# Expert loop of the mixture-of-experts stage: regrouping the per-trip step order and the trip in which the gating step of each expert runs

A Trainium2 kernel in Tile, reviewed for correctness before it was run.

## The reference

~~~python
import jax, jax.numpy as jnp
from jax import lax
import numpy as np
D_MODEL = 1024
BATCH = 1
SEQ = 2048
DEPTH = 1
PLE_DIM = 256
EPS = 1e-6
GM_WIDTH = 512
GM_GROUPS = 8
GM_CHUNK = 128
HG_HEADS = 4
HG_KEY = 128
HG_VAL = 128
HG_CHUNK = 64
HG_KW = HG_HEADS * HG_KEY
HG_VW = HG_HEADS * HG_VAL
IN_SPLITS = [GM_WIDTH, GM_WIDTH, HG_KW, HG_KW, HG_VW, HG_VW, D_MODEL, D_MODEL]
IN_COLS = sum(IN_SPLITS)
N_GROUPS = 4
EXP_PER_GROUP = 8
N_EXPERTS = N_GROUPS * EXP_PER_GROUP
TOP_K = 2
D_EXPERT = 512
MOE_BLOCK = 128
kernel_name = "hybrid_gmlp_hgrn2_hmoe_block"
def rmsnorm(x, g):
    xf = x.astype(jnp.float32)
    y = xf * lax.rsqrt(jnp.mean(xf * xf, axis=-1, keepdims=True) + EPS)
    return y.astype(x.dtype) * g
def layernorm(x, g, b):
    xf = x.astype(jnp.float32)
    mu = jnp.mean(xf, axis=-1, keepdims=True)
    var = jnp.mean(jnp.square(xf - mu), axis=-1, keepdims=True)
    y = (xf - mu) * lax.rsqrt(var + EPS)
    return y.astype(x.dtype) * g + b
def gmlp_branch(u, v, ln_g, ln_b, w_sp, b_sp):
    B, S, _ = u.shape
    n_c = S // GM_CHUNK
    dg = GM_WIDTH // GM_GROUPS
    v = layernorm(v, ln_g, ln_b).reshape(B, n_c, GM_CHUNK, GM_GROUPS, dg)
    mask = jnp.tril(jnp.ones((GM_CHUNK, GM_CHUNK), dtype=bool))
    w = jnp.where(mask[None], w_sp, jnp.zeros_like(w_sp))
    s = jnp.einsum('gts,bcsgd->bctgd', w, v) + b_sp.T[:, :, None]
    return u * s.reshape(B, S, GM_WIDTH)
def hgrn2_branch(q, f_raw, i_in, og, lb, norm_g):
    B, S, _ = q.shape
    C = HG_CHUNK
    n_c = S // C
    dt = q.dtype
    qf = jax.nn.silu(q.astype(jnp.float32)).reshape(B, n_c, C, HG_HEADS, HG_KEY)
    f = lb + (1.0 - lb) * jax.nn.sigmoid(f_raw.astype(jnp.float32))
    log_f = jnp.log(f).reshape(B, n_c, C, HG_HEADS, HG_KEY)
    k = (1.0 - f).reshape(B, n_c, C, HG_HEADS, HG_KEY)
    v = i_in.astype(jnp.float32).reshape(B, n_c, C, HG_HEADS, HG_VAL)
    b = jnp.cumsum(log_f, axis=2)
    b_last = b[:, :, -1:]
    q_dec = qf * jnp.exp(b)
    k_inv = k * jnp.exp(-b)
    k_end = k * jnp.exp(b_last - b)
    mask = jnp.tril(jnp.ones((C, C), dtype=bool))
    att = jnp.einsum('bcthk,bcshk->bchts', q_dec, k_inv)
    att = jnp.where(mask, att, jnp.zeros_like(att))
    o_intra = jnp.einsum('bchts,bcshv->bcthv', att, v)
    dS = jnp.einsum('bcshk,bcshv->bchkv', k_end, v)
    decay = jnp.exp(b_last[:, :, 0])
    def step(s_prev, inp):
        dec, ds = inp
        return dec[..., None] * s_prev + ds, s_prev
    s0 = jnp.zeros((B, HG_HEADS, HG_KEY, HG_VAL), jnp.float32)
    _, s_starts = lax.scan(step, s0, (jnp.moveaxis(decay, 1, 0), jnp.moveaxis(dS, 1, 0)))
    o_inter = jnp.einsum('bcthk,cbhkv->bcthv', q_dec, s_starts)
    o = (o_intra + o_inter).reshape(B, S, HG_HEADS, HG_VAL)
    o = o * lax.rsqrt(jnp.mean(o * o, axis=-1, keepdims=True) + EPS)
    o = o * norm_g.astype(jnp.float32).reshape(HG_HEADS, HG_VAL)
    return o.reshape(B, S, HG_VW).astype(dt) * jax.nn.sigmoid(og)
def hier_moe(h, w_grp, w_exp, w1, w3, w2):
    B, S, D = h.shape
    T = B * S
    xt = h.reshape(T, D)
    grp_logits = (xt @ w_grp).astype(jnp.float32)
    grp_prob = jax.nn.softmax(grp_logits, axis=-1)
    p_g, g_sel = lax.top_k(grp_prob, 1)
    exp_logits = (xt @ w_exp).astype(jnp.float32).reshape(T, N_GROUPS, EXP_PER_GROUP)
    sel_logits = jnp.take_along_axis(exp_logits, g_sel[:, :, None], axis=1)[:, 0]
    top_l, top_e = lax.top_k(sel_logits, TOP_K)
    gate = jax.nn.softmax(top_l, axis=-1) * p_g
    A = T * TOP_K
    eid = (g_sel * EXP_PER_GROUP + top_e).reshape(A)
    tok = jnp.repeat(jnp.arange(T, dtype=jnp.int32), TOP_K)
    wa = gate.reshape(A)
    order = jnp.argsort(eid)
    eid_s, tok_s, w_s = eid[order], tok[order], wa[order]
    counts = jnp.bincount(eid, length=N_EXPERTS)
    padded = ((counts + MOE_BLOCK - 1) // MOE_BLOCK) * MOE_BLOCK
    pad_end = jnp.cumsum(padded)
    pad_start = pad_end - padded
    start = jnp.cumsum(counts) - counts
    rank = jnp.arange(A, dtype=jnp.int32) - start[eid_s]
    dest = pad_start[eid_s] + rank
    n_blk = -(-A // MOE_BLOCK) + N_EXPERTS
    P = n_blk * MOE_BLOCK
    buf = jnp.zeros((P, D), xt.dtype).at[dest].set(xt[tok_s])
    blk_start = jnp.arange(n_blk, dtype=jnp.int32) * MOE_BLOCK
    blk_e = jnp.minimum(jnp.searchsorted(pad_end, blk_start, side='right'), N_EXPERTS - 1)
    def expert_block(args):
        xb, e = args
        return (jax.nn.silu(xb @ w1[e]) * (xb @ w3[e])) @ w2[e]
    ybuf = lax.map(expert_block, (buf.reshape(n_blk, MOE_BLOCK, D), blk_e)).reshape(P, D)
    contrib = ybuf[dest] * w_s[:, None].astype(xt.dtype)
    out = jax.ops.segment_sum(contrib, tok_s, num_segments=T)
    return out.reshape(B, S, D)
def setup_inputs(seed: int = 0) -> dict:
    key = jax.random.key(seed)
    ks = jax.random.split(key, 24)
    def nrm(k, shape, scale):
        return jax.random.normal(k, shape, jnp.float32) * scale
    def gain(k, shape):
        return 1.0 + 0.05 * jax.random.normal(k, shape, jnp.float32)
    L = DEPTH
    return {
        "x": nrm(ks[0], (BATCH, SEQ, D_MODEL), 1.0),
        "p": nrm(ks[1], (DEPTH, BATCH, SEQ, PLE_DIM), 1.0),
        "g_mix": gain(ks[2], (L, D_MODEL)),
        "w_in": nrm(ks[3], (L, D_MODEL, IN_COLS), D_MODEL ** -0.5),
        "gm_ln_g": gain(ks[4], (L, GM_WIDTH)),
        "gm_ln_b": nrm(ks[5], (L, GM_WIDTH), 0.02),
        "gm_w_sp": nrm(ks[6], (L, GM_GROUPS, GM_CHUNK, GM_CHUNK), 0.1 * GM_CHUNK ** -0.5),
        "gm_b_sp": gain(ks[7], (L, GM_GROUPS, GM_CHUNK)),
        "w_up_a": nrm(ks[8], (L, GM_WIDTH, D_MODEL), GM_WIDTH ** -0.5),
        "hg_lb_param": gain(ks[9], (L + 1, HG_KW)),
        "hg_norm_g": gain(ks[10], (L, HG_VW)),
        "w_up_b": nrm(ks[11], (L, HG_VW, D_MODEL), HG_VW ** -0.5),
        "w_out": nrm(ks[12], (L, D_MODEL, D_MODEL), D_MODEL ** -0.5),
        "g_ffn": gain(ks[13], (L, D_MODEL)),
        "w_grp": nrm(ks[14], (L, D_MODEL, N_GROUPS), D_MODEL ** -0.5),
        "w_exp": nrm(ks[15], (L, D_MODEL, N_EXPERTS), D_MODEL ** -0.5),
        "w1": nrm(ks[16], (L, N_EXPERTS, D_MODEL, D_EXPERT), D_MODEL ** -0.5),
        "w3": nrm(ks[17], (L, N_EXPERTS, D_MODEL, D_EXPERT), D_MODEL ** -0.5),
        "w2": nrm(ks[18], (L, N_EXPERTS, D_EXPERT, D_MODEL), D_EXPERT ** -0.5),
        "g_ple": gain(ks[19], (L, D_MODEL)),
        "w_pg": nrm(ks[20], (L, D_MODEL, D_MODEL), D_MODEL ** -0.5),
        "w_ple": nrm(ks[21], (L, PLE_DIM, D_MODEL), PLE_DIM ** -0.5),
        "g_final": gain(ks[22], (D_MODEL,)),
    }
def reference(x, p, g_mix, w_in, gm_ln_g, gm_ln_b, gm_w_sp, gm_b_sp, w_up_a,
              hg_lb_param, hg_norm_g, w_up_b, w_out, g_ffn, w_grp, w_exp,
              w1, w3, w2, g_ple, w_pg, w_ple, g_final):
    lb_all = jnp.cumsum(jax.nn.softmax(hg_lb_param.astype(jnp.float32), axis=0), axis=0)
    split_idx = [int(s) for s in np.cumsum(IN_SPLITS)[:-1]]
    for i in range(DEPTH):
        h = rmsnorm(x, g_mix[i])
        z = h @ w_in[i]
        u, v, hq, hf, hi, hog, gate_a, gate_b = jnp.split(z, split_idx, axis=-1)
        y_a = gmlp_branch(jax.nn.gelu(u), jax.nn.gelu(v), gm_ln_g[i], gm_ln_b[i], gm_w_sp[i], gm_b_sp[i])
        y_b = hgrn2_branch(hq, hf, hi, hog, lb_all[i], hg_norm_g[i])
        merged = jax.nn.sigmoid(gate_a) * (y_a @ w_up_a[i]) + jax.nn.sigmoid(gate_b) * (y_b @ w_up_b[i])
        x = x + merged @ w_out[i]
        h = rmsnorm(x, g_ffn[i])
        x = x + hier_moe(h, w_grp[i], w_exp[i], w1[i], w3[i], w2[i])
        h = rmsnorm(x, g_ple[i])
        x = x + jax.nn.sigmoid(h @ w_pg[i]) * (p[i] @ w_ple[i])
    return rmsnorm(x, g_final)
_drawn_inputs = setup_inputs
def setup_inputs(seed=0):
    import zlib
    import numpy as np
    out = dict(_drawn_inputs(seed))
    spreads = {}
    factors = {'gm_ln_g': 26.176, 'gm_ln_b': 42.9, 'hg_lb_param': 21.832, 'g_ple': 6.708}
    for name, (base, spread) in spreads.items():
        noise = np.random.default_rng([zlib.crc32(name.encode()), seed]).standard_normal(out[name].shape)
        drawn = base * np.exp(spread * noise) if base else spread * noise
        out[name] = __import__('jax').numpy.asarray(drawn.astype(out[name].dtype))
    for name, factor in factors.items():
        out[name] = (out[name] * factor).astype(out[name].dtype)
    return out
~~~

## The kernel before

This version passed the check below.

Parts that the change does not touch are left out, as marked.

~~~python
from contextlib import ExitStack
import concourse.bass as bass
import concourse.tile as tile
from concourse import mybir
from concourse._compat import with_exitstack
from concourse.masks import make_identity
F32 = mybir.dt.float32
F32R = mybir.dt.float32r
BF16 = mybir.dt.bfloat16
I32 = mybir.dt.int32
U32 = mybir.dt.uint32
U8 = mybir.dt.uint8
AF = mybir.ActivationFunctionType
OP = mybir.AluOpType
AX = mybir.AxisListType
SYNC = mybir.DependencyInfo(mybir.DependencyClass.Sync, mybir.DependencyReason.DATA)
NOSYNC = mybir.DependencyInfo(mybir.DependencyClass.NoSync, mybir.DependencyReason.DATA)
PSUM = bass.MemoryType.PSUM
DRAM = bass.MemoryType.DRAM
T = 2048
D = 1024
KT = D // 128
NT = T // 128
TB = 512
NB = T // TB
MB = TB // 128
GW = 512
HW = 512
NH = 4
PLE = 256
NG = 4
EPG = 8
NE = 32
DE = 512
EPS = 1e-6
BIG = 1e30
GB = 7
RB = 3
UB = 30
SPL = 5
W2B = 8
HGRN = "forget0 R query0 R decay0 og0 R og20 forget1 R att0 query1 state0 decay1 og1 read0 R og21 forget2 R R R norm0 att1 query2 decay2 og2 state1 forget3 read1 R norm1 att2 og22 og3 query3 R state2 decay3 R G og23 att3 G read2 G state3 norm2 G read3 norm3"
PART = "h2 l2 P0 P1 h3 l3 T G P2 B0 X h4 l4 B1 h5 l5 x B2 h6 l6 y B3 h7 l7 P3 P4 Y v0 u0 P5 v1 u1 P6 H0 L0 P7 H1 L1 S"
ORDER = [EPG * g + i for i in range(EPG) for g in (0, 1, 3, 2)]
EARLY = 4
E0 = 0, 0, 2, 2
LASTP = 2
POOLK = 7,
CUTS = 0, 512, 768, 1024
XB = 6
PB = 5
SB = 3
STEPS = "load+30 product+00 add+20 r add+21 r turn+20 product+01 sigmoid-11 squares+20 squares+21 mult-11 r plus-11 r squares-10 squares-11 sigmoid+00 hi+20 hi+21 r r r lo+20 r lo+21 r r mult+00 r plus+00 r store-20"
LAST1 = "product+00 product+01 product+02 sigmoid-11 r r r r r r r r r r r r store-20 mult-11 plus-11 squares-10 squares-11 scale-10 store-10 sigmoid+00 mult+00 plus+00 sigmoid+01 mult+01 plus+01"
LAST2 = "squares-10 gain-10 some-11 part-10 sigmoid-12 mult-12 plus-12 some-12 root-10 ends-10"
PGE = 3
FIRST = "load+00 W3 load+10 load+20 w0 w1 P0 w2 P1 w3 P2 w4 P3 w5 P4 P5 sig P6 add+00 add+01 turn+00 hi+00 lo+00 hi+01 lo+01 P7 w6 w7 product+00 add+10 add+11 turn+10 squares+00 squares+01 squares+10 squares+11 add+20 add+21 both hi+10 lo+10 hi+11 lo+11 product+01 turn+20 sigmoid+00 hi+20 lo+20 hi+21 lo+21 mult+00 plus+00 squares+20 squares+21 load+30 gfin"
POOLG = 3
FILL = "HHHHFFFFFFFFF"
def bcast_rows(ap, n, parts=128):
    return bass.AP(tensor=ap.tensor, offset=ap.offset, ap=[[0, parts], [1, n]])
def token_rows(vec, tv, pgrp):
    vec.tensor_single_scalar(tv, tv, 1, op=OP.arith_shift_right)
    vec.tensor_scalar(tv, tv, 4.0, pgrp, op0=OP.mult, op1=OP.add)
@with_exitstack
def tile_hybrid_block(ctx: ExitStack, tc: tile.TileContext, a, out):
    nc = tc.nc
    vec, act, pool, pe = nc.vector, nc.scalar, nc.gpsimd, nc.tensor
    x = a["x"][0]
    p_in = a["p"][0, 0]
    w_in = a["w_in"][0]
    out_r = out[0]
    const = ctx.enter_context(tc.tile_pool(name="const", bufs=1))
    dram = ctx.enter_context(tc.tile_pool(name="dram", bufs=1, space=DRAM))
    h2_d = dram.tile([T * 4, D // 4], F32, name="h2_d")
    tab_d = dram.tile([(T + 128) * NE, 1], I32, name="tab_d")
    y_d = dram.tile([2 * T, D], F32, name="y_d")
    ple_d = [dram.tile([128, D], F32, name=f"ple_d{m}") for m in range(NT)]
    x1_d = [dram.tile([128, D], F32, name=f"x1_d{m}") for m in range(NT)]
    ps_a = ctx.enter_context(tc.tile_pool(name="ps_a", bufs=4, space=PSUM))
    ps_b = ctx.enter_context(tc.tile_pool(name="ps_b", bufs=4, space=PSUM))
    def mm():
        return ps_a.tile([128, 512], F32, name="pa")
    def px():
        return ps_b.tile([128, 512], F32, name="pb")
    ident = const.tile([128, 128], F32, name="ident")
    make_identity(nc, ident)
    eps = const.tile([128, 1], F32, name="eps")
    vec.memset(eps, EPS)
    gate = const.tile([128, NT, 2], F32, name="gate")
    counts = const.tile([1, NE], I32, name="counts")
    codes = const.tile([1, NG], I32, name="codes")
    gple = const.tile([128, KT], F32, name="gple")
    pgrp = const.tile([128, 1], F32, name="pgrp")
    plowf = const.tile([128, 1], F32, name="plowf")
    junk = const.tile([128, 512], BF16, name="junk")
    def after(ins, first):
        tc.add_manual_dep(ins.ins, first.ins.name, NOSYNC, reason="order on one engine")
    def in_order(done):
        prev = {}
        for ins in nc.cur_bb.bb.instructions[done:]:
            if ins.engine in prev:
                tc.add_manual_dep(ins, prev[ins.engine].name, NOSYNC, reason="order on one engine")
            prev[ins.engine] = ins
    def rsqrt(y, v, tmp, on_pool=False):
        vec.tensor_scalar(y.bitcast(I32), v.bitcast(I32), -0.5, 1597463007.0, op0=OP.mult, op1=OP.add)
        for _ in range(3):
            if on_pool:
                pool.tensor_tensor(tmp, y, y, op=OP.mult)
                pool.tensor_tensor(tmp, tmp, v, op=OP.mult)
                pool.tensor_scalar(tmp, tmp, -0.5, 1.5, op0=OP.mult, op1=OP.add)
                pool.tensor_tensor(y, y, tmp, op=OP.mult)
                continue
            vec.tensor_tensor(tmp, y, y, op=OP.mult)
            vec.scalar_tensor_tensor(tmp, tmp, -0.5, v, op0=OP.mult, op1=OP.mult)
            vec.scalar_tensor_tensor(y, tmp, 1.5, y, op0=OP.add, op1=OP.mult)
    def rms_scale(ss, n, pl, on_pool=False):
        rs = pl.tile([128, n], F32, name="rs")
        tmp = pl.tile([128, n], F32, name="tmp")
        tot = pl.tile([128, n], F32, name="tot")
        vec.tensor_tensor(tot, ss[:, :, 0], ss[:, :, 1], op=OP.add)
        vec.tensor_scalar(tot, tot, 1.0 / D, EPS, op0=OP.mult, op1=OP.add)
        rsqrt(rs, tot, tmp, on_pool)
        return rs
    with ExitStack() as fin, ExitStack() as route_ctx, ExitStack() as moe_ctx:
        mix_ctx = ExitStack()
        t2 = fin.enter_context(tc.tile_pool(name="t2", bufs=1))
        wple = t2.tile([128, 2, D], F32, name="wple")
        pT = t2.tile([128, 2, TB], F32, name="pT")
        pq = route_ctx.enter_context(tc.tile_pool(name="pq", bufs=1))
        mr = route_ctx.enter_context(tc.tile_pool(name="mr", bufs=1))
        rt = route_ctx.enter_context(tc.tile_pool(name="rt", bufs=1))
        sm = route_ctx.enter_context(tc.tile_pool(name="sm", bufs=2))
        wx = route_ctx.enter_context(tc.tile_pool(name="wx", bufs=8))
        r13 = [fin.enter_context(tc.tile_pool(name="r13a", bufs=4, side="right", reuse_waits="tile"))]
        gran = mix_ctx.enter_context(tc.tile_pool(name="gran", bufs=GB, side="right"))
        wraw = mix_ctx.enter_context(tc.tile_pool(name="wraw", bufs=RB, side="right"))
        mc = mix_ctx.enter_context(tc.tile_pool(name="mc", bufs=1, side="right"))
        wk = mix_ctx.enter_context(tc.tile_pool(name="wk", bufs=UB, side="right"))
        C = {}
        def u(name, dt=F32):
            return wk.tile([128, TB], dt, name=name, tag="u")
        def mcols(name, src, n):
            t = mc.tile([128, n], F32, name=name)
            nc.sync.dma_start(t, src.rearrange("(n p) -> p n", p=128))
            return t
        def wgran(src, n2, n3):
            raw = wraw.tile([128, n2, n3], F32, name="wraw", tag="wraw")
            C["gran"] = nc.sync.dma_start(raw, src)
            hi = gran.tile([128, n2, n3], F32R, name="whi", tag="whi")
            lo = gran.tile([128, n2, n3], F32R, name="wlo", tag="wlo")
            n = C["n"] = C.get("n", -1) + 1
            whi = act.activation(hi, raw, AF.Copy)
            wlo = (pool if n < POOLG else vec).tensor_tensor(lo, raw, hi.bitcast(F32), op=OP.subtract)
            if POOLG <= n < POOLG + 3:
                k = min(KT - 1, 2 * (n - POOLG) + 1)
# ... lines 157 to 197 left out
        mc.tile([128, 1024], F32, name="gap")
        def setup_hgrn():
            C["hng"] = mcols("hng", a["hg_norm_g"][0], NH)
            lbp = [mcols(f"lbp{i}", a["hg_lb_param"][i], NH) for i in range(2)]
            lbm = mc.tile([128, NH], F32, name="lbm")
# ... lines 203 to 208 left out
            C["lb"] = lb = mc.tile([128, NH], F32, name="lb")
            vec.tensor_tensor(lb, lbp[0], lbm, op=OP.mult)
            C["oml"] = oml = mc.tile([128, NH], F32, name="oml")
            vec.tensor_scalar(oml, lb, -1.0, 1.0, op0=OP.mult, op1=OP.add)
            C["moml"] = moml = mc.tile([128, NH], F32, name="moml")
            vec.tensor_scalar(moml, oml, -1.0, None, op0=OP.mult)
            ones = mc.tile([128, 128], F32, name="ones")
            vec.memset(ones, 1.0 / 128.0)
            C["ones"] = mc.tile([128, 128], F32R, name="onesr")
            vec.tensor_copy(C["ones"], ones)
            C["cmask"] = cmask = mc.tile([128, TB], F32, name="cmask")
# ... lines 220 to 226 left out
            C["amask"] = amask = mc.tile([128, 4, 128], U8, name="amask")
            vec.tensor_copy(amask, af)
            C["attm"] = [mc.tile([128, 4, 128], F32, name=f"attm{i}") for i in range(2)]
            C["qz"] = [mc.tile([128, TB], F32, name=f"qz{i}") for i in range(2)]
            for i in range(2):
                vec.memset(C["attm"][i], 0.0)
            C["S0"] = [[mc.tile([128, 128], F32, name=f"S0_{h}_{i}") for i in range(2)] for h in range(NH)]
            for h in range(NH):
                vec.memset(C["S0"][h][0], 0.0)
        def setup_gmlp():
            C["lng"] = mcols("lng", a["gm_ln_g"][0], 4)
            C["wspT"] = wspT = mc.tile([128, 8, 128], F32, name="wspT")
# ... lines 239 to 247 left out
            C["gmB"] = gmB = mc.tile([128, 4, 128], F32, name="gmB")
# ... lines 249 to 263 left out
        def setup_route():
            C["gffn"] = gffn = mr.tile([128, D], F32, name="gffn")
            after(nc.sync.dma_start(gffn, bcast_rows(a["g_ffn"][0], D)), C["gran"])
            C["wr"] = wr = mr.tile([128, KT, 100], F32R, name="wr")
# ... lines 268 to 271 left out
            C["gcol"] = gcol = mr.tile([128, KT], F32, name="gcol")
# ... lines 273 to 275 left out
            C["iota32"] = iota32 = mr.tile([128, NE], F32, name="iota32")
            pool.iota(iota32, pattern=[[1, NE]], base=0, channel_multiplier=0, allow_small_or_imprecise_dtypes=True)
            C["wt4"] = wt4 = mr.tile([128, MB, NG], F32, name="wt4")
            pool.iota(wt4, pattern=[[0, MB], [-1, NG]], base=NG, channel_multiplier=0,
                      allow_small_or_imprecise_dtypes=True)
            C["tokval"] = tokval = mr.tile([128, NT, 2], I32, name="tokval")
            pool.iota(tokval, pattern=[[256, NT], [1, 2]], base=0, channel_multiplier=2)
            C["before"] = before = mr.tile([128, 128], BF16, name="before")
# ... lines 284 to 286 left out
            C["onesb"] = onesb = mr.tile([128, 128], BF16, name="onesb")
            vec.memset(onesb, 1.0)
            C["acc"] = acc = mr.tile([128, NE], BF16, name="acc")
            vec.memset(acc, 0.0)
            C["bits"] = bits = mr.tile([1, 3, NE], F32, name="bits")
# ... lines 292 to 294 left out
            pidx = sm.tile([128, 1], I32, name="pidx")
            plow = sm.tile([128, 1], I32, name="plow")
# ... lines 297 to 306 left out
        def load_x(b):
            xs = []
            ss = sm.tile([128, MB, 2], F32, name="ss")
            for m in range(MB):
                r0 = b * TB + m * 128
                hs = []
                for c in range(2):
                    xt = wx.tile([128, TB], F32, name="xt", tag="xt")
# ... lines 315 to 317 left out
                xs.append(hs)
            parts = [((0, 1), rms_scale(ss[:, 0:2], 2, sm)), ((2, 3), rms_scale(ss[:, 2:4], 2, sm))] if b == 0 else \
                [(range(MB), rms_scale(ss, MB, sm))]
            for c in range(2):
# ... lines 322 to 325 left out
        def build_h(xs):
            h = []
            for k in range(KT):
# ... lines 329 to 332 left out
                if k % 2 == 0:
                    t = r13[0].tile([128, 4, TB], F32R, name="h", tag="w13")
# ... lines 335 to 340 left out
        class Head:
# ... lines 342 to 392 left out
            def state(self):
# ... lines 394 to 400 left out
                for c in range(8):
                    dst = sg[c // 4][:, c % 4] if c < 7 else C["S0"][self.h][(self.b + 1) % 2]
                    vec.scalar_tensor_tensor(dst, self.Ss[c], self.eb[:, c * 64 + 63:c * 64 + 64], pd[c % 2][:, c // 2],
                                             op0=OP.mult, op1=OP.add)
# ... lines 405 to 427 left out
        def gmlp(h_t, ya):
# ... lines 429 to 442 left out
            mv = sm.tile([128, MB, 2], F32, name="mv")
            for m in range(MB):
                st = sm.tile([128, 6], F32, name="st")
                vec.bn_stats(st, vt[m])
                vec.bn_aggr(mv[:, m], st)
            vr = sm.tile([128, MB], F32, name="vr")
            vy = sm.tile([128, MB], F32, name="vy")
            vtmp = sm.tile([128, MB], F32, name="vtmp")
# ... lines 451 to 492 left out
        def load_x1(b):
            x1 = []
            for m in range(MB):
                r0 = b * TB + m * 128
                hs = []
                for c in range(2):
                    xr = wx.tile([128, TB], F32, name="x1l", tag="xt") if b + 1 == NB else u("x1")
# ... lines 500 to 503 left out
        def out_proj(b, mg, x1, ss, between):
            for cg in range(4):
# ... lines 506 to 510 left out
                if cg % 2:
                    for m in range(MB):
                        mt = b * MB + m
                        (pool if b + 1 < NB or c == 0 else nc.sync).dma_start(x1_d[mt][:, 512 * c:512 * c + 512], x1[m][c])
                        act.activation(junk, x1[m][c], AF.Square, accum_out=ss[:, m, c:c + 1])
        def column(k, x1, new):
# ... lines 517 to 532 left out
        def router(b, x1, ss, pl, k0, new, new_h):
# ... lines 534 to 551 left out
            for m in range(MB):
                mt = b * MB + m
                hx = new_h()
                for c in range(2):
                    for P in range(2):
                        cs = slice(256 * P, 256 * P + 256)
                        jk = lambda t: t.rearrange("p (j k) -> p j k", k=KT)
                        vec.scalar_tensor_tensor(hx[c][:, cs].rearrange("p (k j) -> p j k", k=KT), jk(x1[m][c][:, cs]),
                                                 rs[:, m:m + 1], jk(C["gffn"][:, 512 * c:512 * c + 512][:, cs]),
                                                 op0=OP.mult, op1=OP.mult)
                    (nc.sync if b + 1 == NB else pool).dma_start(
                        h2_d[mt * 512:(mt + 1) * 512].rearrange("(t P) c -> t P c", P=4)[:, 2 * c:2 * c + 2],
                        hx[c].rearrange("p (P f) -> p P f", P=2))
                yield
        def route(b, pt, rs):
            L = rt.tile([128, MB, 36], F32, name="L")
# ... lines 568 to 570 left out
            gm = rt.tile([128, MB], F32, name="gm")
            vec.tensor_reduce(gm, gl, axis=AX.X, op=OP.max)
            gmb = gm[:, :, None].to_broadcast([128, MB, NG])
            gq = rt.tile([128, MB, NG], F32, name="gq")
            vec.tensor_tensor(gq, gl, gmb, op=OP.is_equal)
            vec.tensor_tensor(gq, gq, C["wt4"], op=OP.mult)
            gw = rt.tile([128, MB], F32, name="gw")
# ... lines 578 to 580 left out
            ep = rt.tile([128, MB, NE], F32, name="ep")
# ... lines 582 to 584 left out
            m8 = rt.tile([128, MB, 8], F32, name="m8")
            i8 = rt.tile([128, MB, 8], U32, name="i8")
# ... lines 587 to 589 left out
            ef = rt.tile([128, MB, 2], F32, name="ef")
            vec.tensor_copy(ef, i8[:, :, 0:2])
            oh = rt.tile([128, MB, 2, NE], F32, name="oh")
# ... lines 593 to 595 left out
            ab = rt.tile([128, MB, NE], BF16, name="ab")
# ... lines 597 to 604 left out
            rk = rt.tile([128, MB, 2], F32, name="rk")
# ... lines 606 to 609 left out
            ad = rt.tile([128, MB, 2], I32, name="ad")
# ... lines 611 to 621 left out
            ge = rt.tile([128, MB, NG], F32, name="ge")
# ... lines 623 to 625 left out
            pg = rt.tile([128, MB], F32, name="pg")
            vec.tensor_reduce(pg, ge, axis=AX.X, op=OP.add)
            vec.reciprocal(pg, pg)
            ed = rt.tile([128, MB], F32, name="ed")
# ... lines 630 to 632 left out
            er = rt.tile([128, MB], F32, name="er")
# ... lines 634 to 643 left out
        def behind_rows(ld):
            for ins in first:
                tc.add_manual_dep(ld.ins, ins.ins.name, SYNC, reason="the rows come first")
        def load_expert(i):
            e = ORDER[i]
            w13, w2 = [], []
            for t in range(4):
                raw = r13[i % 2].tile([128, 2, 2, 512], F32, name="w13r", tag="w13")
# ... lines 652 to 658 left out
            for k in range(4):
                w2.append(rw.tile([128, D], F32, name="w2r", tag="w2", bufs=W2B))
# ... lines 661 to 667 left out
        for b in range(NB):
# ... lines 669 to 677 left out
            gm = gmlp(h_t, ya)
            ro = router(*pend, u, u_pair) if pend else iter(())
            hd = [Head(b, h, it, h_t) for h in range(NH)]
            for step in HGRN.split():
# ... lines 682 to 685 left out
                elif step == "R":
                    next(ro, None)
                else:
                    getattr(hd[int(step[-1])], step[:-1])()
            for _ in ro:
                pass
# ... lines 692 to 698 left out
            else:
                pturn = {1: pT, 2: pq.tile([128, 2, TB], F32, name="pT2"), 3: pT}
                praw = pq.tile([128, MB, PLE], F32, name="praw")
# ... lines 702 to 715 left out
            ss = sm.tile([128, MB, 2], F32, name="ss1")
            parts = []
            def columns(cg):
                if b + 1 == NB:
                    for _ in range(E0[cg]):
                        next(loading)
                    parts.extend(column(k, x1, u) for k in {2: range(4), 3: range(4, 6)}.get(cg, ()))
            out_proj(b, mg, x1, ss, columns)
            pl = mm() if parts else None
            for k, part in enumerate(parts):
                logits(pl, k, part)
# ... lines 727 to 733 left out
        code = sm.tile([1, 3, NG], F32, name="code")
# ... lines 735 to 741 left out
        xe = moe_ctx.enter_context(tc.tile_pool(name="xe", bufs=1, side="right", reuse_waits="tile"))
        rw = moe_ctx.enter_context(tc.tile_pool(name="rw", bufs=1, side="right", reuse_waits="tile"))
        rh_ctx = ExitStack()
        rh = rh_ctx.enter_context(tc.tile_pool(name="rh", bufs=4, side="right", reuse_waits="tile"))
        pgraw = []
        def load_pg(k2, behind=None):
            t = r13[0].tile([128, 2, D], F32, name="pgraw", tag="w13")
# ... lines 749 to 776 left out
        class Expert:
# ... lines 778 to 781 left out
            def fetch(self):
                self.rows = rows = xe.tile([128, 6, 256], F32, name="rows", tag="rows", bufs=2)
# ... lines 784 to 786 left out
            def X(self):
                self.xr = xe.tile([128, KT, 192], F32, name="xr", tag="xr", bufs=2)
                turn_rows(self.xr, self.rows)
            def x(self):
                self.xhi = xl.tile([128, KT, 128], F32R, name="xhi", tag="xhi", bufs=2)
                act.activation(self.xhi, self.xr[:, :, 0:128], AF.Copy)
            def y(self):
                self.xlo = xl.tile([128, KT, 128], F32R, name="xlo", tag="xlo", bufs=2)
                vec.tensor_tensor(self.xlo, self.xr[:, :, 0:128], self.xhi.bitcast(F32), op=OP.subtract)
            def raw(self, k):
                return self.w13[k] if k < KT else self.w2[k - KT].rearrange("p (n c) -> p n c", n=2)
            def hi(self, k):
                t = xe.tile([128, 2, 512], F32R, name="ehi", tag="ehi", bufs=SPL)
                act.activation(t, self.raw(k), AF.Copy)
                self.parts[k] = t, None
            def lo(self, k):
                hi = self.parts[k][0]
                t = xe.tile([128, 2, 512], F32R, name="elo", tag="elo", bufs=SPL)
# ... lines 805 to 814 left out
            def S(self):
                self.g = xl.tile([128, 512], F32, name="g", tag="g", bufs=1)
# ... lines 817 to 822 left out
            def G(self):
                self.ghi = xl.tile([128, 256], F32R, name="ghi", tag="ghi", bufs=1)
                act.activation(self.ghi, self.pt[:, 0:256], AF.Copy)
                self.glo = xl.tile([128, 256], F32R, name="glo", tag="glo", bufs=1)
                vec.tensor_tensor(self.glo, self.pt[:, 0:256], self.ghi.bitcast(F32), op=OP.subtract)
                self.gt = xl.tile([128, 256], F32, name="gt", tag="gt", bufs=1)
                act.activation(self.gt, self.pt[:, 256:512], AF.Copy)
            def B(self, k):
# ... lines 831 to 833 left out
                if k < 2:
                    hi, lo = self.parts.pop(KT + k)
                    pairs = [(self.ghi, hi), (self.ghi, lo), (self.glo, hi)]
                else:
                    pairs = [(self.gt, self.raw(KT + k))]
                for i, (g, w) in enumerate(pairs):
                    for c in range(2):
                        pe.matmul(self.py[c], g[:, js], w[:, c], start=k == 0 and i == 0, stop=k == 3)
            def Y(self):
                y = xe.tile([128, D], F32, name="y", tag="y", bufs=2)
# ... lines 844 to 846 left out
            def some(self, s):
# ... lines 848 to 853 left out
                t = xl.tile([128, 128], F32, name="sg", tag="sg", bufs=2)
# ... lines 855 to 857 left out
                st = xl.tile([128, 128], F32, name="st", tag="sg", bufs=2)
# ... lines 859 to 864 left out
                yz = xl.tile([128, 256], F32, name="yz", tag="yz", bufs=1)
                act.activation(yz, pz[:, 0:256], AF.Copy)
                put(yz, ym[s][:, self.e:self.e + 1])
            def rest(self):
                e = self.e
                n = nc.values_load(counts[0:1, e:e + 1], min_val=0, max_val=T)
                with tc.For_i(192, n, 128) as r:
                    tv = xe.tile([128, 4], I32, name="tvd", tag="tvd", bufs=1)
# ... lines 873 to 876 left out
                    yv = xe.tile([128, 1], I32, name="yvd", tag="yvd", bufs=1)
                    for q in range(4):
                        vec.tensor_copy(yv[32 * q:32 * q + 32], tv[32 * q:32 * q + 32, q:q + 1])
                    token_rows(vec, tv, pgrp)
                    gx = xe.tile([128, 4, 256], F32, name="gx", tag="y", bufs=2)
                    vec.memset(gx, 0.0)
                    gather(gx, tv)
                    xt = xe.tile([128, KT, 128], F32, name="xt", tag="y", bufs=2)
                    turn_rows(xt, gx)
                    ph = [mm() for _ in range(2)]
                    for k in range(KT):
                        for n in range(2):
                            pe.matmul(ph[n], xt[:, k], self.w13[k][:, n], start=k == 0, stop=k == KT - 1)
                    t = xl.tile([128, 512], F32, name="rg", tag="yz", bufs=1)
                    act.activation(t, ph[0], AF.Silu)
                    vec.tensor_tensor(t, ph[1], t, op=OP.mult)
                    pt = px()
                    for j in range(4):
                        pe.transpose(pt[:, 128 * j:128 * j + 128], t[:, 128 * j:128 * j + 128], ident)
                    vec.tensor_copy(t, pt)
                    py = [mm() for _ in range(2)]
                    for k in range(4):
                        for c in range(2):
                            pe.matmul(py[c], t[:, 128 * k:128 * k + 128], self.w2[k][:, 512 * c:512 * c + 512],
                                      start=k == 0, stop=k == 3)
                    yr = xe.tile([128, D], F32, name="yr", tag="y", bufs=2)
                    for c in range(2):
                        act.activation(yr[:, 512 * c:512 * c + 512], py[c], AF.Copy)
                    put(yr, yv)
        def ple():
            for m4 in range(1, NB):
                if m4 == 3:
                    ple_turn(praw, pturn[3])
                for m in range(MB):
                    o = xe.tile([128, D], F32, name="po", tag="rows", bufs=2)
                    ple_tile(m, pturn[m4], o)
                    nc.sync.dma_start(ple_d[m4 * MB + m], o)
                    yield
        def h_pair():
            t = rh.tile([128, 2, 512], F32, name="hxp", tag="rh")
            return [t[:, 0], t[:, 1]]
        fill = ple()
        yi = xe.tile([128, NE], I32, name="yi")
        ym = [xe.tile([128, NE], I32, name=f"ym{j}") for j in range(2)]
        traw, tokidx = (xe.tile([128, 6 * NE], I32, name=n) for n in ("traw", "tokidx"))
        for step in FILL:
            next({"F": fill, "H": last, "E": loading}[step])
        for _ in fill:
            pass
        load_table()
        ex = [Expert(i) for i in range(NE)]
        first.append(ex[0].fetch())
        ex[1].fetch()
        ex[0].w13, ex[0].w2 = list(loading)[-1]
        te = traw.rearrange("p (q e) -> p q e", e=NE)
        for j in range(2):
            vec.tensor_scalar(ym[j], te[:, 4 + j], 4.0, pgrp, op0=OP.mult, op1=OP.add)
        for q in range(4):
            ps = slice(32 * q, 32 * q + 32)
            vec.tensor_copy(yi[ps], te[ps, q])
        route_ctx.close()
        rh_ctx.close()
        r13.append(moe_ctx.enter_context(tc.tile_pool(name="r13b", bufs=4, side="right", reuse_waits="tile")))
        xl = moe_ctx.enter_context(tc.tile_pool(name="xl", bufs=1, reuse_waits="tile"))
        codes_r, loads = [], []
        def load(src, top):
            done = len(nc.cur_bb.bb.instructions)
            n = nc.values_load(src, min_val=0, max_val=top)
            loads.extend(nc.cur_bb.bb.instructions[done:])
            return n
        done = len(nc.cur_bb.bb.instructions)
        for k in range(2):
            ex[0].hi(k)
            ex[0].lo(k)
        ex[0].X()
        ex[0].x()
        ex[0].y()
        in_order(done)
        for i in range(NE + 1):
            was, now, then = (ex[j] if 0 <= j < NE else None for j in (i - 1, i, i + 1))
            if i == 0:
                for g in range(NG):
                    codes_r.append(load(codes[0:1, g:g + 1], 8 ** EPG - 1))
            done = len(nc.cur_bb.bb.instructions)
            if then:
                then.w13, then.w2 = list(load_expert(i + 1))[-1]
                if i == 0:
                    first.clear()
            elif now:
                nc.sync.dma_start(gple, a["g_ple"][0].rearrange("(n p) -> p n", p=128))
                for k2 in range(PGE):
                    load_pg(k2)
                praw = xe.tile([128, MB, PLE], F32, name="praw0", tag="rows", bufs=2)
                ple_rows(0, praw)
            if i + 2 < NE:
                ex[i + 2].fetch()
            if now is None:
                ple_turn(praw, pT)
            for word in PART.split():
                name, k = word[0], int(word[1:] or 0)
                if name in "TGBY":
                    if was:
                        getattr(was, name)(*([k] if name == "B" else []))
                elif name in "HLXxy":
                    if then:
                        getattr(then, {"H": "hi", "L": "lo"}.get(name, name))(*([k] if name in "HL" else []))
                elif now:
                    if name in "vu":
                        k += KT
                    getattr(now, {"h": "hi", "l": "lo", "v": "hi", "u": "lo"}.get(name, name))(*([k] if name != "S" else []))
            in_order(done)
            if now:
                code, bit = codes_r[now.e // EPG], 8 ** (now.e % EPG)
                with tc.If((code & bit) != 0):
                    now.some(0)
                    with tc.If((code & 2 * bit) != 0):
                        now.some(1)
                        with tc.If((code & 4 * bit) != 0):
                            now.rest()
        moe_ctx.close()
        wg_p = fin.enter_context(tc.tile_pool(name="wg_p", bufs=1, side="right", reuse_waits="tile"))
        fp = fin.enter_context(tc.tile_pool(name="fp", bufs=3, side="right", reuse_waits="tile"))
        fs = fin.enter_context(tc.tile_pool(name="fs", bufs=4, side="right", reuse_waits="tile"))
        gfin = fs.tile([128, D], F32, name="gfin", bufs=1)
        y_v = y_d.rearrange("(m p j) d -> m p j d", p=128, j=2)
        class Tile:
            def __init__(self, mt):
                self.mt = mt
                self.xt = fp.tile([128, D], F32, name="xt", bufs=XB)
                nc.sync.dma_start(self.xt, x1_d[mt])
                self.yt = fp.tile([128, 2, D], F32, name="yt", bufs=2)
                self.load = nc.sync.dma_start(self.yt, y_v[mt])
                if mt >= MB:
                    self.pt = fp.tile([128, D], F32, name="pt", bufs=PB)
                    nc.sync.dma_start(self.pt, ple_d[mt])
                self.ps, self.sg = [], {}
                ends = CUTS if mt + 1 == NT else (0, 512, D)
                self.cs = [slice(*e) for e in zip(ends, ends[1:])]
                self.ws = [e.stop - e.start for e in self.cs]
            def add(self, j):
                vec.scalar_tensor_tensor(self.xt, self.yt[:, j], gate[:, self.mt, j:j + 1], self.xt,
                                         op0=OP.mult, op1=OP.add)
            def squares(self, c):
                if c == 0:
                    self.ss = fs.tile([128, 4], F32, name="ss", bufs=6)
                act.activation(junk, self.xt[:, 512 * c:512 * c + 512], AF.Square, accum_out=self.ss[:, c:c + 1])
            def some(self, c):
                act.activation(junk[:, 0:self.ws[c]], self.xt[:, self.cs[c]], AF.Square, accum_out=self.ss[:, c:c + 1])
            def scale(self, n):
                for _ in scales([self]):
                    pass
            def part(self, n):
                v = self.ss[:, 3:4]
                vec.tensor_scalar(v, self.ss[:, 0:1], self.ss[:, 1:2], 1.0 / D, op0=OP.add, op1=OP.mult)
                vec.tensor_scalar(v, v, EPS, None, op0=OP.add)
            def root(self, n):
                v, y, tmp = (fs.tile([128, 1], F32, name=name, bufs=6) for name in ("rv", "ry", "rt"))
                vec.scalar_tensor_tensor(v, self.ss[:, 2:3], 1.0 / D, self.ss[:, 3:4], op0=OP.mult, op1=OP.add)
                rsqrt(y, v, tmp)
                self.rs = y
            def turn(self, n):
                self.hhi = fp.tile([128, KT, 128], F32R, name="hhi")
                self.hlo = fp.tile([128, KT, 128], F32R, name="hlo")
                self.pp = []
                for k2 in range(2):
                    pp = px().rearrange("p (k c) -> p k c", k=4)
                    for k4 in range(4):
                        k = 4 * k2 + k4
                        pe.transpose(pp[:, k4], self.xt[:, k * 128:(k + 1) * 128], ident)
                    self.pp.append(pp)
            def hi(self, k2):
                act.activation(self.hhi[:, 4 * k2:4 * k2 + 4], self.pp[k2], AF.Copy)
            def lo(self, k2):
                ks = slice(4 * k2, 4 * k2 + 4)
                vec.tensor_tensor(self.hlo[:, ks], self.pp[k2], self.hhi[:, ks].bitcast(F32), op=OP.subtract)
            def product(self, c):
                cs = self.cs[c]
                ps = mm()[:, 0:self.ws[c]]
                for k in range(KT):
                    hi, lo = wpg[k]
                    pe.matmul(ps, self.hhi[:, k], hi[:, cs], start=k == 0, stop=False)
                    pe.matmul(ps, self.hhi[:, k], lo[:, cs], start=False, stop=False)
                    pe.matmul(ps, self.hlo[:, k], hi[:, cs], start=False, stop=k == KT - 1)
                self.ps.append(ps)
            def sigmoid(self, c):
                self.sg[c] = fp.tile([128, 512], F32, name="sg", bufs=SB)[:, 0:self.ws[c]]
                act.activation(self.sg[c], self.ps[c], AF.Sigmoid, scale=self.rs)
            def mult(self, c):
                vec.tensor_tensor(self.sg[c], self.sg[c], (self.pt if self.mt >= MB else done[self.mt])[:, self.cs[c]],
                                  op=OP.mult)
            def plus(self, c):
                o = self.xt[:, self.cs[c]]
                vec.tensor_tensor(o, o, self.sg[c], op=OP.add)
            def gain(self, n):
                vec.tensor_tensor(self.xt[:, 0:512], self.xt[:, 0:512], gfin[:, 0:512], op=OP.mult)
            def ends(self, n):
                cs = slice(0, 512), slice(512, D)
                act.activation(self.xt[:, cs[0]], self.xt[:, cs[0]], AF.Copy, scale=self.rs)
                vec.scalar_tensor_tensor(self.xt[:, cs[1]], self.xt[:, cs[1]], self.rs, gfin[:, cs[1]],
                                         op0=OP.mult, op1=OP.mult)
                for c in cs:
                    nc.sync.dma_start(out_r[self.mt * 128:(self.mt + 1) * 128, c], self.xt[:, c])
            def store(self, n):
                vec.scalar_tensor_tensor(self.xt, self.xt, self.rs, gfin, op0=OP.mult, op1=OP.mult)
                pool.dma_start(out_r[self.mt * 128:(self.mt + 1) * 128], self.xt)
        def scales(ts):
            n = len(ts)
            v, y, tmp = (fs.tile([128, n], F32, name=name, bufs=6) for name in ("rv", "ry", "rt"))
            for i, t in enumerate(ts):
# ... lines 1086 to 1100 left out
        def step(mt, word):
# ... lines 1102 to 1110 left out
            elif word[0] == "w":
                k = int(word[1:])
                hi = wg_p.tile([128, D], F32R, name=f"pghi{k}")
                lo = wg_p.tile([128, D], F32R, name=f"pglo{k}")
                g = gple[:, k:k + 1]
                if k in POOLK:
                    pool.tensor_scalar(pgraw[k], pgraw[k], g, None, op0=OP.mult)
                    act.activation(hi, pgraw[k], AF.Copy)
                    pool.tensor_tensor(lo, pgraw[k], hi.bitcast(F32), op=OP.subtract)
                else:
                    act.activation(hi, pgraw[k], AF.Copy, scale=g)
                    vec.scalar_tensor_tensor(lo, pgraw[k], g, hi.bitcast(F32), op0=OP.mult, op1=OP.subtract)
                wpg.append((hi, lo))
            elif word[0] == "P":
                m, c = divmod(int(word[1:]), 2)
                if c == 0:
                    done.append(fp.tile([128, D], F32, name="pt", bufs=PB))
                ple_tile(m, pT, done[m], (c,))
            else:
                name, i, n = word[:-3], mt + int(word[-3:-1]), int(word[-1])
                if name == "load":
                    if i < NT:
                        ts[i] = Tile(i)
                elif i in ts:
                    getattr(ts[i], name)(n)
        begun = len(nc.cur_bb.bb.instructions)
        for mt in range(NT + 1):
            turn = scales([ts[i] for i in (mt - 2, mt + 1) if i in ts]) if mt > 0 else None
            for word in (LAST2 if mt == NT else LAST1 if mt == NT - 1 else STEPS if mt else FIRST).split():
                if word == "both":
                    for _ in scales([ts[0], ts[1]]):
                        pass
                else:
                    step(mt, word)
        in_order(begun)
_INS = ["x", "p", "g_mix", "w_in", "gm_ln_g", "gm_ln_b", "gm_w_sp", "gm_b_sp", "w_up_a", "hg_lb_param",
        "hg_norm_g", "w_up_b", "w_out", "g_ffn", "w_grp", "w_exp", "w1", "w3", "w2", "g_ple", "w_pg",
        "w_ple", "g_final"]
def kernel(**inputs):
# ... lines 1150 to 1154 left out
    for name in _INS:
        arr = np.ascontiguousarray(inputs[name])
        arrays[f"in_{name}_dram"] = arr
        aps[name] = nc.dram_tensor(f"in_{name}_dram", arr.shape, mybir.dt.from_np(arr.dtype),
                                   kind="ExternalInput").ap()
    o = nc.dram_tensor("out_0_dram", (1, T, D), F32, kind="ExternalOutput").ap()
# ... lines 1161 to 1165 left out
~~~

## The change

The expert loop is software-pipelined: in each trip one expert's first products run while the previous expert's second products finish and the next expert's weights are split. The change moves the SiLU-and-multiply step `S` from the end of an expert's own trip to the head of the following trip, where it runs on `was`. The products `P0 P1` now come directly after it, ahead of the splits `h2 l2`. TensorE can then start the new expert's products while ScalarE and VectorE gate the previous expert, and the gating no longer stands before the conditional block.

~~~diff
--- before.py
+++ after.py
@@ -39,9 +39,9 @@
 UB = 30
 SPL = 5
 W2B = 8
 HGRN = "forget0 R query0 R decay0 og0 R og20 forget1 R att0 query1 state0 decay1 og1 read0 R og21 forget2 R R R norm0 att1 query2 decay2 og2 state1 forget3 read1 R norm1 att2 og22 og3 query3 R state2 decay3 R G og23 att3 G read2 G state3 norm2 G read3 norm3"
-PART = "h2 l2 P0 P1 h3 l3 T G P2 B0 X h4 l4 B1 h5 l5 x B2 h6 l6 y B3 h7 l7 P3 P4 Y v0 u0 P5 v1 u1 P6 H0 L0 P7 H1 L1 S"
+PART = "S P0 P1 h2 l2 h3 l3 T G P2 B0 X h4 l4 B1 h5 l5 x B2 h6 l6 y B3 h7 l7 P3 P4 Y v0 u0 P5 v1 u1 P6 H0 L0 P7 H1 L1"
 ORDER = [EPG * g + i for i in range(EPG) for g in (0, 1, 3, 2)]
 EARLY = 4
 E0 = 0, 0, 2, 2
 LASTP = 2
@@ -973,18 +973,18 @@
             if now is None:
                 ple_turn(praw, pT)
             for word in PART.split():
                 name, k = word[0], int(word[1:] or 0)
-                if name in "TGBY":
+                if name in "STGBY":
                     if was:
                         getattr(was, name)(*([k] if name == "B" else []))
                 elif name in "HLXxy":
                     if then:
                         getattr(then, {"H": "hi", "L": "lo"}.get(name, name))(*([k] if name in "HL" else []))
                 elif now:
                     if name in "vu":
                         k += KT
-                    getattr(now, {"h": "hi", "l": "lo", "v": "hi", "u": "lo"}.get(name, name))(*([k] if name != "S" else []))
+                    getattr(now, {"h": "hi", "l": "lo", "v": "hi", "u": "lo"}.get(name, name))(k)
             in_order(done)
             if now:
                 code, bit = codes_r[now.e // EPG], 8 ** (now.e % EPG)
                 with tc.If((code & bit) != 0):
~~~

## The check

The check is the build for the chip, then a run in the instruction-level simulator with its race detector on. The run must end, and the outputs must be finite and agree with the reference within bounds. The ways it can end:

A. it passes
B. a data race: two accesses to the same memory (SBUF, PSUM or DRAM) that nothing orders, a PSUM bank conflict among them
C. a semaphore race: a wait that different increments can meet, or an increment or clear that is not ordered with a wait and can change what the wait sees
D. deadlock or hang: instructions wait on each other for ever, whether the build finds the cycle, the simulator stops, or the run times out
E. NaN or inf turns up in an output or on the way
F. wrong values: finite, but they differ from the reference by more than the check allows
G. a read of memory that was never written or still holds another tile's data, or an access out of bounds
H. the build refuses the kernel: no space, an operand or instruction that the hardware rules do not allow, or a check of the builder such as low-precision accumulation
I. the chip stops the program with an error

## The review, before the run

**Dispatch and trip counts.** `S` joins `"STGBY"`, so it runs on `was`. Before, it ran on `now` for i = 0..31. Now it runs on `ex[i-1]` for i = 1..32, because the loop is `range(NE + 1)`. Each expert is gated exactly once.
- At i = 0 `was` is None and the word is skipped. At i = 32 `now` is None, but `S T G B0..B3 Y` still run for expert 31.
- The `now` branch is left with `h l P v u`, all of which take `k`, so the unconditional `(k)` is right.
- `T` still follows `S`, so `self.g` exists when it is transposed.

**PSUM `pa`, four slots: the place that deserves the least trust.** An expert's two first-product banks now stay live across the `tc.If`.
- Before the If, `Y` has released the two `py` banks of expert i-1. Two slots are held by expert i and two are free.
- `rest()` makes two `ph` and later two `py`. The SiLU and the multiply read `ph` before the transposes, and `py` is first written after those, so two slots suffice.
- In-body release is already relied on: `gx`, `xt` and `yr` share tag `"y"` with `bufs=2` in the same loop body.
- `some()` is partly hidden. Its tiles are `[128, 128]` and its result is `pz[:, 0:256]`, which suggests one or two banks for the first products and one afterwards. A slot is taken at first write, so that also fits. Only three or more simultaneously live `mm()` tiles would block the build.
- - In the next trip `P0` takes the two free slots.
- `X` runs while two first-product banks and two `py` banks are live, in both versions. `turn_rows` inside `rest()` takes nothing from `pa`.

**Ordering of the moved read.** TensorE writes the first products before the If, and `S` reads them after it. Tile tracks this read-after-write. Dependencies across the If existed already: `g` was written before it and transposed after it, and `H0 L0 H1 L1` feed `P0 P1` of the following trip. The If's matmuls go to other banks, so they neither collide with the held data nor clear its bits.

**`g`, one slot.** `S` of expert i writes it after `T` of expert i-1 read it, a whole trip earlier. `some` and `rest` use tags `sg` and `yz`, not `g`.

**Weight splits, `SPL = 5`.** At the head of a trip parts 8 and 9 of `was` and parts 0 and 1 of `now` are live, which is four. `P0 P1` now precede `h2`, so two are released first and pressure falls. Parts 0 and 1 exist in every trip: they are made before the loop for expert 0, then by `H0 L0 H1 L1`. `P2` still follows `h2 l2`.

**Engine chains from `in_order(done)`.**
- ScalarE begins with the SiLU, whose inputs were finished in the previous trip.
- TensorE begins with `P0`, which does not need `S`. `T` then waits for VectorE's multiply, which precedes `l2`. No cycle appears.
- The `w2` loads for expert i+1 wait for `B3` of expert i-1, which now depends on `S` in the same trip. If those loads sat ahead of `S` on ScalarE, they would already have sat ahead of `G` in the passing version and blocked there.
- In trip 32 `ple_turn(praw, pT)` precedes `S`. The `rows` slot it needs is long released.

**Numerics and uninitialised reads.** The operations, operands and accumulation order are the same, so values cannot shift. `S` reads banks fully written by `P0..P7`.

**Build limits.** No tile, pool or shape changes.

Chances: A 0.92, B 0.015, C 0.005, D 0.035, E 0.003, F 0.007, G 0.007, H 0.006, I 0.002.

Forecast: A

## The result

The version deadlocked.

~~~text
DeadlockException: Deadlock detected!
Tile pa_27839 (needed by I-27628, BassTileConditionalBlock from kernel.py::990) is waiting for a slot of tag 'pa' (without tag= or offset=, a tile's tag is its name) of pool 'ps_a' (bufs=4); only 1 of that tag's slots is held (by pa_27512), but this control-flow block can't start until as many are free as its body uses.
If the tiles on a line above must be live at the same time, raise bufs= for their tag or give some of them another tag.
  line 1161, in kernel: with tile.TileContext(nc) as tc:
~~~

## The repair

A later version passed the same check. Against the failing version:

~~~diff
--- before.py
+++ after.py
@@ -888,19 +888,19 @@
                         for n in range(2):
                             pe.matmul(ph[n], xt[:, k], self.w13[k][:, n], start=k == 0, stop=k == KT - 1)
                     t = xl.tile([128, 512], F32, name="rg", tag="yz", bufs=1)
                     act.activation(t, ph[0], AF.Silu)
                     vec.tensor_tensor(t, ph[1], t, op=OP.mult)
                     pt = px()
                     for j in range(4):
                         pe.transpose(pt[:, 128 * j:128 * j + 128], t[:, 128 * j:128 * j + 128], ident)
                     vec.tensor_copy(t, pt)
-                    py = [mm() for _ in range(2)]
+                    py = [px() for _ in range(2)]
                     for k in range(4):
                         for c in range(2):
                             pe.matmul(py[c], t[:, 128 * k:128 * k + 128], self.w2[k][:, 512 * c:512 * c + 512],
                                       start=k == 0, stop=k == 3)
                     yr = xe.tile([128, D], F32, name="yr", tag="y", bufs=2)
                     for c in range(2):
                         act.activation(yr[:, 512 * c:512 * c + 512], py[c], AF.Copy)
                     put(yr, yv)
         def ple():
~~~

## Why

The fault is the move of `S` in `PART` from the tail to the head, together with `if name in "STGBY":`. `S` for an expert now runs in the trip after its products. The trip's conditional block now stands between the two.

In code order within trip i:
1. `P0` to `P7` write the first products of `now`.
2. `with tc.If((code & bit) != 0):` follows. Counting down from the second hunk of the change, which starts at line 973, this is line 990, the line the message names. Its body holds `now.some(0)`, `now.some(1)` and `now.rest()`.
3. In trip i+1, `S` on `was` reads the products for the last time.

The holder `pa_27512` has a lower number than the block's I-27628, which fits a tile made before the block. It also fits a first-product tile: the `py` tiles that `B` fills are finished with at `Y`, also before the block. The waiter is the block, on behalf of `pa_27839`, a tile of its body. The holder's release needs `S`, which stands after the block. The block cannot start until the release happens.

The slot arithmetic follows from the printed body. `rest()` calls `mm()` four times, in `ph = [mm() for _ in range(2)]` and `py = [mm() for _ in range(2)]`, and `ps_a` has `bufs=4`. The message says the block "can't start until as many are free as its body uses". One slot held leaves three, and three were not enough, so the body counts as using all four.

It does not help that `ph` is read out before `py` is first written. That limits what is live inside the body, but the rule is applied at entry. In the earlier version `S` ended the trip and `Y` came before it, so no `pa` slot needed to be held at the `If`, and four could be free.

The repair is one line: `py = [px() for _ in range(2)]`. `rest()` now asks `ps_a` for two tiles instead of four, so the block can start while a product is still held. `S` stays at the head of the trip. This is a cure: the circular wait is gone, and no check was switched off. The cost moves to `ps_b`, also four slots, where `rest()` now visibly takes three (`pt` and two `py`) besides whatever `turn_rows` takes. The passing run shows that this fits.

In the change, placing `P0 P1` before `h2 l2` and simplifying the call to `(k)` have no part in the fault. The products precede the block in either order, and the remaining `now` words all take `k`.

Three points stay open.
- The review counted two live product tiles, while the tool reports one held slot. The second may sit in another pool, or its reader may already have been placed. The lines with `P` and `S` are left out.
- How many `pa` tiles `some()` uses is not shown. The repair bounds the whole body at three or fewer only if the same single slot is held.
- The message does not say which trip stuck. In code order, a product's last read already stands after the block at i = 0. Nor does it name `S` or say what keeps it behind the block, only that one `pa` slot stayed held.

Putting `S` back at the end of its own trip also removes the wait, and the earlier version passed that way.

## On a chip

The build stopped, so no program from this version reached a chip, and nothing was run on one. The rule that failed belongs to the builder's slot allocation, as the tool message states. By the printed code, `ph` in `rest()` is read out before `py` is written, so the deadlock is not shown to be a limit of the silicon.

## The review in hindsight

The review picked the right place: "An expert's two first-product banks now stay live across the `tc.If`." It then cleared it with "The SiLU and the multiply read `ph` before the transposes, and `py` is first written after those, so two slots suffice." That counts tiles live at one moment. It assumes the block may start with fewer free slots than its body uses, relying on releases inside the body.

The support offered was "`gx`, `xt` and `yr` share tag `"y"` with `bufs=2` in the same loop body". Three tiles in two slots show reuse after entry. They do not show that the block may enter while one of those slots is held from outside.

An `If` is scheduled as one unit, so the free slots at its start needed their own count. The printed code gave four `mm()` calls in `rest()` and `bufs=4`, and the review itself had product tiles held past line 990. The earlier order needed none held there, a margin the change removed.

The condition "Only three or more simultaneously live `mm()` tiles would block the build" repeats the same error. D received 0.035.

## What to carry to other kernels

When a change moves a tile's last reader to the far side of a conditional or loop block, count that tag's slots at the block's entry. Subtract the slots held across it from `bufs`, and compare the rest with all the slots the body uses, nested blocks and rare paths included. Do not count on reuse inside the body to lower that demand: here three free slots of four were refused, although `rest()` reads `ph` out before it writes `py`. Moving some of the body's tiles to another pool can cure it, but that pool's slots then need the same count.
